# A change to a kernel

A Trainium2 kernel in Tile for eight cores. Each change is traced through the code before it is run; then its result is given, and at the end why.

## The inputs

From the reference program:

~~~python
D_MODEL = 1024
BATCH = 1
SEQ = 512
DEPTH = 1
PLE_DIM = 256
EPS = 1e-6
RET_HEADS = 4
RET_DK = 128
RET_DV = 128
RET_CHUNK = 128
SWA_HEADS = 8
SWA_KV_HEADS = 2
SWA_GROUP = SWA_HEADS // SWA_KV_HEADS
SWA_HD = 64
WINDOW = 128
N_GROUPS = 4
EXPERTS_PER_GROUP = 8
N_EXPERTS = N_GROUPS * EXPERTS_PER_GROUP
EXPERT_FF = 256
TOP_K = 2
RET_QK = RET_HEADS * RET_DK
RET_V = RET_HEADS * RET_DV
SWA_Q = SWA_HEADS * SWA_HD
SWA_KV = SWA_KV_HEADS * SWA_HD
IN_SPLITS = (RET_QK, RET_QK, RET_V, RET_V, SWA_Q, SWA_KV, SWA_KV, D_MODEL, D_MODEL)
IN_WIDTH = sum(IN_SPLITS)
kernel_name = "hybrid_retention_swa_hmoe_block"
_drawn_inputs = setup_float32
def setup_float32(seed: int = 0) -> dict:
    key = jax.random.key(0)
    ks = jax.random.split(key, 26)
    f32 = jnp.float32
    L = DEPTH
    def nrm(k, shape, scale):
        return jax.random.normal(k, shape, f32) * scale
    def gain(k, shape):
        return 1.0 + 0.02 * jax.random.normal(k, shape, f32)
    return dict(
        x=nrm(ks[0], (BATCH, SEQ, D_MODEL), 1.0),
        p=nrm(ks[1], (L, BATCH, SEQ, PLE_DIM), 1.0),
        mix_norm_g=gain(ks[2], (L, D_MODEL)),
        w_in=nrm(ks[3], (L, D_MODEL, IN_WIDTH), D_MODEL ** -0.5),
        ret_gn_g=gain(ks[4], (L, RET_V)),
        ret_gn_b=nrm(ks[5], (L, RET_V), 0.02),
        w_ret_o=nrm(ks[6], (L, RET_V, D_MODEL), RET_V ** -0.5),
        q_norm_g=gain(ks[7], (L, SWA_HD)),
        k_norm_g=gain(ks[8], (L, SWA_HD)),
        attn_sinks=nrm(ks[9], (L, SWA_HEADS), 0.5),
        w_swa_o=nrm(ks[10], (L, SWA_Q, D_MODEL), SWA_Q ** -0.5),
        w_out=nrm(ks[11], (L, D_MODEL, D_MODEL), D_MODEL ** -0.5),
        ffn_norm_g=gain(ks[12], (L, D_MODEL)),
        w_router_group=nrm(ks[13], (L, D_MODEL, N_GROUPS), D_MODEL ** -0.5),
        b_router_group=nrm(ks[14], (L, N_GROUPS), 0.01),
        w_router_expert=nrm(ks[15], (L, D_MODEL, N_EXPERTS), D_MODEL ** -0.5),
        b_router_expert=nrm(ks[16], (L, N_EXPERTS), 0.01),
        w_exp_gate=nrm(ks[17], (L, N_EXPERTS, D_MODEL, EXPERT_FF), D_MODEL ** -0.5),
        w_exp_up=nrm(ks[18], (L, N_EXPERTS, D_MODEL, EXPERT_FF), D_MODEL ** -0.5),
        w_exp_down=nrm(ks[19], (L, N_EXPERTS, EXPERT_FF, D_MODEL), EXPERT_FF ** -0.5),
        ple_gate_norm_g=gain(ks[20], (L, D_MODEL)),
        w_ple_gate=nrm(ks[21], (L, D_MODEL, D_MODEL), D_MODEL ** -0.5),
        w_ple=nrm(ks[22], (L, PLE_DIM, D_MODEL), PLE_DIM ** -0.5),
        ple_norm_g=gain(ks[23], (L, D_MODEL)),
    )
def setup_float32(seed=0):
    import zlib
    import numpy as np
    out = dict(_drawn_inputs(seed))
    spreads = {}
    factors = {'ret_gn_g': 3.476,
     'q_norm_g': 5.031,
     'k_norm_g': 5.143,
     'b_router_group': 10.976,
     'b_router_expert': 9.1,
     'ple_gate_norm_g': 23.318,
     'ple_norm_g': 20.236,
     'ret_gn_b': 4.873,
     'attn_sinks': 8.0,
     'ffn_norm_g': 2.869}
    for name, (base, spread) in spreads.items():
        noise = np.random.default_rng([zlib.crc32(name.encode()), seed]).standard_normal(out[name].shape)
        drawn = base * np.exp(spread * noise) if base else spread * noise
        out[name] = __import__('jax').numpy.asarray(drawn.astype(out[name].dtype))
    for name, factor in factors.items():
        out[name] = (out[name] * factor).astype(out[name].dtype)
    return out
def setup_inputs():
    return {k: jnp.asarray(v).astype(jnp.bfloat16) for k, v in setup_float32(0).items()}
~~~

## The kernel

This version passes the check below.

~~~python
import numpy as np
import concourse.bass as bass
import concourse.tile as tile
from concourse import mybir
F32 = mybir.dt.float32
F16 = mybir.dt.float16
BF = mybir.dt.bfloat16
ACT = mybir.ActivationFunctionType
OP = mybir.AluOpType
AX = mybir.AxisListType
GROUPS = [list(range(8))]
EPS = 1e-6
C = 64
def input_shard_spec():
    m = ("core_a", "core_b", "hbm")
    return {
        "p": (None, None, m, None),
        "w_exp_gate": (None, m, None, None),
        "w_exp_up": (None, m, None, None),
        "w_exp_down": (None, m, None, None),
    }
def _consts():
    i = np.arange(128)
    ident = np.eye(128, dtype=np.float16)
    h = np.arange(4, dtype=np.float64)
    lg = np.log1p(-np.exp2(-5.0 - h))
    d = np.arange(512)[None, :] - i[:, None]
    dec = np.where(d[None] >= 0, np.exp(np.maximum(d, 0)[None] * lg[:, None, None]), 0.0) * 128.0 ** -0.5
    rel = i[:, None] + 128 - np.arange(256)[None, :]
    inw = (rel >= 0) & (rel < 128)
    slopes = np.exp2(-8.0 * np.arange(1, 9) / 8)
    swab = np.where(inw[None], -slopes[:, None, None] * rel[None], -1e30)
    pair = ((i[:, None] % 64) == (i[None, :] % 64)).astype(np.float32) / 1024.0
    tri = ((i[:, None] < 64) & (i[:, None] < (i[None, :] % 64))).astype(np.float16)
    ones0 = np.repeat((i[:, None] < 64), 128, axis=1).astype(np.float16)
    iota1 = np.repeat(np.arange(1, C + 1)[None], 128, axis=0).astype(np.float16)
    c16 = np.concatenate([ident, tri, ones0, iota1], axis=1)
    return c16, pair, dec.astype(np.float16), swab.astype(np.float32)
class _Ordered:
    def __init__(self, tc, eng):
        self._tc, self._eng = tc, eng
    def __getattr__(self, name):
        f = getattr(self._eng, name)
        def call(*a, **k):
            i = f(*a, **k)
            self._tc.keep_in_program_order(i)
            return i
        return call
def kernel(tc, ins, outs):
    nc = tc.nc
    out = outs[0]
    V, S, G, PE = (_Ordered(tc, e) for e in (nc.vector, nc.scalar, nc.gpsimd, nc.tensor))
    SP = nc.sync
    c16_np, pair_np, dec_np, swab_np = _consts()
    c16_d = nc.inline_tensor(c16_np, name="c16c")
    pair_d = nc.inline_tensor(pair_np, name="pairc")
    dec_d = nc.inline_tensor(dec_np, name="decc")
    swab_d = nc.inline_tensor(swab_np, name="swabc")
    pid = nc.partition_id()
    from contextlib import ExitStack
    es = ExitStack()
    cst = es.enter_context(tc.sbuf_pool(name="cst", bufs=1))
    ps = es.enter_context(tc.psum_pool(name="ps", bufs=1))
    def T(shape, dt, name, **k):
        return cst.tile(shape, dt, name=name, **k)
    def PT(shape, dt, name, tag, bufs):
        return ps.tile(shape, dt, name=name, tag=tag, bufs=bufs)
    def mmp(name, shape=(128, 512)):
        return PT(list(shape), F32, name, "mm", 5)
    def tpp(name, shape=(128, 1024)):
        return PT(list(shape), F16, name, "tp", 2)
    def tpp2(name):
        return PT([128, 512], F32, name, "tp", 2)
    x2d = ins["x"][0]
    w2d = ins["w_in"][0]
    xt = [T([128, 1024], BF, f"xt{t}") for t in range(4)]
    wB = T([128, 8, 384], BF, "wB", tag="C8", bufs=1)
    wA = T([128, 8, 512], BF, "wA", tag="B8", bufs=1)
    c16 = T([128, 448], F16, "c16")
    gm8 = T([8, 128], BF, "gm8")
    qg = T([64, 2], BF, "qg")
    sink = T([128, 1], BF, "sink")
    swab = T([128, 256], F32, "swab")
    dec = T([128, 512], F16, "dec")
    gngb = T([128, 2, 64], BF, "gngb")
    xo = T([128, 512], BF, "xo")
    po = T([64, 256], BF, "po")
    pair = T([128, 128], F32, "pair")
    Wo = T([128, 8, 1024], BF, "Wo", tag="W16", bufs=1)
    Wout = T([128, 8, 1024], BF, "Wout")
    gfb = T([128, 512], BF, "gfb")
    gpb = T([128, 512], BF, "gpb")
    gp8 = T([8, 128], BF, "gp8")
    wr = T([128, 8, 36], BF, "wr")
    rb = T([128, 36], BF, "rb")
    wple = T([128, 2, 1024], BF, "wple")
    Wgu = T([128, 4, 8, 512], BF, "Wgu")
    Wd = T([128, 4, 2, 1024], BF, "Wd")
    mhalf = T([128, 8], F32, "mhalf")
    V.memset(mhalf[:], -0.5)
    warm = T([128, 8], F32, "warm")
    S.activation(warm[:], mhalf[:], ACT.Exp)
    wz = T([128, 512], F16, "wz")
    V.memset(wz[:], 0.0)
    dum = PT([128, 512], F32, "dum", "dum", 1)
    def keep_warm(n):
        for _ in range(n):
            PE.matmul(dum[:], wz[:, 0:128], wz[:], start=True, stop=True)
    keep_warm(9)
    wst = []
    def after(i, dep):
        tc.add_manual_dep(i.ins, dep.ins.name, mybir.DependencyInfo(mybir.DependencyClass.Sync, mybir.DependencyReason.DATA),
                          reason="weight stream order")
    def small(dst, src, **kw):
        i = SP.dma_start(out=dst, in_=src, **kw)
        tc.keep_in_program_order(i)
        return i
    def stream(dst, src, depth=4, gate=None):
        i = small(dst, src)
        if len(wst) >= depth:
            after(i, wst[-depth])
        if gate is not None:
            after(i, gate)
        wst.append(i)
    def wcol(dst, c0, c1, off, n):
        small(dst, w2d[:, c0:c1].rearrange("(k p) c -> p k c", p=128)[:, :, bass.ds(off, n)])
    small(xt[0][:], x2d[0:128, :])
    small(xt[1][:], x2d[128:256, :])
    small(c16[:], c16_d[:, :])
    small(gm8[:], ins["mix_norm_g"][0].rearrange("(k p) -> k p", p=128))
    small(xt[2][:], x2d[256:384, :])
    small(xt[3][:], x2d[384:512, :])
    wcol(wB[:, :, 192:256], 2048, 2560, pid * 64, 64)
    for i in range(2):
        wcol(wB[:, :, 256 + 64 * i:320 + 64 * i], 2560 + 128 * i, 2688 + 128 * i, (pid // 4) * 64, 64)
    for i in (1, 0):
        wcol(wA[:, :, 128 * i:128 + 128 * i], 512 * i, 512 * i + 512, (pid // 2) * 128, 128)
    small(qg[:, 0:1], ins["q_norm_g"][0].rearrange("(p o) -> p o", o=1))
    small(qg[:, 1:2], ins["k_norm_g"][0].rearrange("(p o) -> p o", o=1))
    small(sink[:], ins["attn_sinks"][0:1, bass.ds(pid, 1)].partition_broadcast(128))
    small(swab[:], swab_d[bass.ds(pid, 1), :, :].rearrange("a p f -> (a p) f"))
    small(dec[:], dec_d[bass.ds(pid // 2, 1), :, :].rearrange("a p f -> (a p) f"))
    wcol(wB[:, :, 64:128], 1024, 1536, pid * 64, 64)
    wcol(wB[:, :, 0:64], 1024, 1536, (pid // 2) * 128 + 64 - (pid % 2) * 64, 64)
    wcol(wB[:, :, 128:192], 1536, 2048, pid * 64, 64)
    for a, nm in enumerate(("ret_gn_g", "ret_gn_b")):
        small(gngb[:, a, :], ins[nm][0:1, bass.ds(pid * 64, 64)].partition_broadcast(128))
    wcol(wA[:, :, 256:512], 2816, 4864, pid * 256, 256)
    smalls = [(pair[:], pair_d[:, :])]
    for hh in range(2):
        smalls.append((xo[64 * hh:64 * hh + 64, :], x2d[bass.ds(pid * 64, 64), 512 * hh:512 * hh + 512]))
        smalls.append((gfb[64 * hh:64 * hh + 64, :], ins["ffn_norm_g"][0:1, 512 * hh:512 * hh + 512].partition_broadcast(64)))
    for lo, nm in ((64, "w_swa_o"), (0, "w_ret_o")):
        for i in range(4):
            stream(Wo[lo:lo + 64, 2 * i:2 * i + 2], ins[nm][0, 128 * i:128 * i + 128].rearrange("(s p) c -> p s c", p=64))
            if smalls:
                small(*smalls.pop(0))
    for k in range(8):
        stream(Wout[:, k], ins["w_out"][0, 128 * k:128 * k + 128, :])
    small(wr[:, :, 0:4], ins["w_router_group"][0].rearrange("(k p) c -> p k c", p=128))
    small(wr[:, :, 4:36], ins["w_router_expert"][0].rearrange("(k p) c -> p k c", p=128))
    small(rb[:, 0:4], ins["b_router_group"][0:1, :].partition_broadcast(128))
    small(rb[:, 4:36], ins["b_router_expert"][0:1, :].partition_broadcast(128))
    gu = [(e, i, a) for e in range(4) for i in range(2) for a in range(2)]
    def expert_gu(n, gate=None):
        for _ in range(n):
            e, i, a = gu.pop(0)
            nm = ("w_exp_gate", "w_exp_up")[a]
            stream(Wgu[:, e, 4 * i:4 * i + 4, 256 * a:256 * a + 256], ins[nm][0, e, 512 * i:512 * i + 512].rearrange("(k p) c -> p k c", p=128), 3, gate)
    expert_gu(2)
    ident = c16[:, 0:128]
    id2 = T([128, 128], F16, "id2")
    ident_bf = T([128, 128], BF, "ident_bf")
    tri = c16[:, 128:256]
    ones0 = c16[:, 256:384]
    iota1 = c16[:, 384:448]
    junk = T([128, 1024], F16, "junk")
    def rsqrt(dst, ms, n):
        G.tensor_tensor(out=dst, in0=ms, in1=mhalf[:, 0:n], op=OP.pow)
    def half_sum(parts, name, mul=1.0):
        pp = tpp2(name + "p")
        for n, part in enumerate(parts):
            PE.matmul(pp[:, 0:1], pair[:], part, start=(n == 0), stop=(n == len(parts) - 1))
        m_ = T([128, 1], F32, name + "m")
        V.tensor_scalar(m_[:], pp[:, 0:1], EPS, mul, OP.add, OP.mult)
        r_ = T([128, 1], F32, name + "r")
        rsqrt(r_[:], m_[:], 1)
        return r_, m_
    def sumsq(src, name):
        s_ = T([128, 1], F32, name + "s")
        S.activation(junk[:, 0:src.free_size()], src, ACT.Square, accum_out=s_[:])
        return s_[:]
    hT = T([128, 8, 512], F16, "hT", tag="A8", bufs=1)
    ss = T([128, 4], F32, "ss")
    ms = T([128, 4], F32, "ms")
    rs = T([128, 4], F32, "rs")
    gmF = T([128, 8], F32, "gmF")
    vS = T([128, 4, 64], F16, "vS")
    sqj = T([128, 4, 128], F32, "sqj")
    qk = T([128, 4, 128], F16, "qk")
    qss = T([128, 8], F32, "qss")
    qms = T([128, 8], F32, "qms")
    qrs = T([128, 8], F32, "qrs")
    qkT = T([64, 2, 512], F16, "qkT")
    qgs = T([64, 1], F32, "qgs")
    sinkf = T([128, 1], F32, "sinkf")
    zb = [mmp(f"zb{u}") for u in range(2)]
    def xsq(t):
        S.activation(junk[:], xt[t][:], ACT.Square, accum_out=ss[:, t:t + 1])
    def xrs(t):
        G.tensor_scalar(ms[:, t:t + 1], ss[:, t:t + 1], 1.0 / 1024, EPS, OP.mult, OP.add)
        rsqrt(rs[:, t:t + 1], ms[:, t:t + 1], 1)
    dg = [T([128, 128], F16, f"dg{t}") for t in range(4)]
    def xdg(t):
        V.tensor_scalar(dg[t][:], ident, rs[:, t:t + 1], None, OP.mult)
    def xtr(t):
        c0 = 0
        for g_, nk in enumerate((4, 2, 2)):
            pt = mmp(f"hTp{t}{g_}") if g_ < 2 else tpp2(f"hTp{t}{g_}")
            for k in range(nk):
                PE.matmul(pt[:, 128 * k:128 * k + 128], xt[t][:, 128 * (c0 + k):128 * (c0 + k) + 128], dg[t][:], start=True, stop=True)
            if g_ < 2:
                V.tensor_tensor(hT[:, c0:c0 + nk, 128 * t:128 * t + 128], pt[:, 0:128 * nk].rearrange("p (k c) -> p k c", k=nk),
                                gmF[:, c0:c0 + nk].unsqueeze(2).to_broadcast([128, nk, 128]), OP.mult)
            else:
                for k in range(nk):
                    S.mul(hT[:, c0 + k, 128 * t:128 * t + 128], pt[:, 128 * k:128 * k + 128], gmF[:, c0 + k:c0 + k + 1])
            c0 += nk
    def b1(t):
        zv = zb[t // 2][:, 192 * (t % 2):192 * (t % 2) + 192]
        for k in range(8):
            PE.matmul(zv, hT[:, k, 128 * t:128 * t + 128], wB[:, k, 192:384], start=(k == 0), stop=(k == 7))
    def qkn(u):
        zv = zb[u][:, 0:384].rearrange("p (t c) -> p t c", t=2)
        S.activation(sqj[:, 2 * u:2 * u + 2, :], zv[:, :, 0:128], ACT.Square)
        V.reduce_sum(qss[:, 4 * u:4 * u + 4], sqj[:, 2 * u:2 * u + 2, :].rearrange("p t (a c) -> p (t a) c", a=2), AX.X)
        V.tensor_scalar(qms[:, 4 * u:4 * u + 4], qss[:, 4 * u:4 * u + 4], 1.0 / 64, EPS, OP.mult, OP.add)
        rsqrt(qrs[:, 4 * u:4 * u + 4], qms[:, 4 * u:4 * u + 4], 4)
        S.copy(vS[:, 2 * u:2 * u + 2, :], zv[:, :, 128:192])
    def qkm(u):
        zv = zb[u][:, 0:384].rearrange("p (t c) -> p t c", t=2)
        for t in range(2):
            V.tensor_tensor(qk[:, 2 * u + t, :].rearrange("p (a c) -> p a c", a=2), zv[:, t, 0:128].rearrange("p (a c) -> p a c", a=2),
                            qrs[:, 4 * u + 2 * t:4 * u + 2 * t + 2].unsqueeze(2).to_broadcast([128, 2, 64]), OP.mult)
    for t in range(4):
        xsq(t)
    pgm = tpp2("pgm")
    PE.matmul(pgm[:, 0:8], gm8[:], ident[0:8, 0:8], start=True, stop=True)
    for t in range(4):
        xrs(t)
    xdg(0)
    V.tensor_copy(gmF[:], pgm[:, 0:8])
    xdg(1)
    xtr(0)
    keep_warm(1)
    xdg(2)
    xtr(1)
    keep_warm(1)
    xdg(3)
    xtr(2)
    keep_warm(1)
    xtr(3)
    V.tensor_copy(ident_bf[:], ident)
    V.tensor_scalar(id2[:], ident, 2.0, None, OP.mult)
    b1(0)
    b1(1)
    b1(2)
    b1(3)
    V.scalar_tensor_tensor(qgs[:], qg[:, 0:1], 0.125, qg[:, 1:2], OP.mult, OP.mult)
    V.tensor_copy(sinkf[:], sink[:])
    qkn(0)
    qkm(0)
    qkn(1)
    rqk = T([128, 2, 512], F16, "rqk")
    pqk = PT([64, 2, 512], F16, "pqk", "tp", 2)
    for a in (1, 0):
        u = 1 - a
        za = mmp(f"za{a}")
        for k in range(8):
            PE.matmul(za[:], wA[:, k, 128 * a:128 * a + 128], hT[:, k, :], start=(k == 0), stop=(k == 7))
        if u == 1:
            qkm(1)
        for t in (2 * u, 2 * u + 1):
            for b in range(2):
                PE.transpose(pqk[:, b, 128 * t:128 * t + 128], qk[:, t, 64 * b:64 * b + 64], ident)
        if u == 0:
            S.mul(qkT[:, 0, 0:256], pqk[:, 0, 0:256], qgs[:])
        else:
            V.tensor_scalar(qkT[:, 0, 256:512], pqk[:, 0, 256:512], qgs[:], None, OP.mult)
        V.tensor_copy(qkT[:, 1, 256 * u:256 * u + 256], pqk[:, 1, 256 * u:256 * u + 256])
        S.copy(rqk[:, a, :], za[:])
    sc = T([128, 4, 256], F32, "sc")
    pr = T([128, 4, 256], F16, "pr")
    mx = T([128, 4], F32, "mx")
    nmx = T([128, 4], F32, "nmx")
    den = T([128, 4], F32, "den")
    esk = T([128, 4], F32, "esk")
    rden = T([128, 4], F32, "rden")
    psc = [mmp(f"psc{i}") for i in range(2)]
    st = [T([128, 512 - 128 * J], F16, f"st{J}") for J in range(4)]
    vR = T([128, 4, 128], F16, "vR")
    sg = T([128, 4, 64], F32, "sg")
    sgA = T([128, 4, 64], F32, "sgA")
    sgB = T([128, 4, 64], F32, "sgB")
    th = T([128, 4, 64], F32, "th")
    def swa_sc(n):
        lo = 128 if n == 0 else 0
        pscn = psc[n % 2][:, 256 * (n // 2):256 * (n // 2) + 256]
        PE.matmul(pscn[:, lo:256], qkT[:, 0, 128 * n:128 * n + 128], qkT[:, 1, 128 * (n - 1) + lo:128 * n + 128],
                  start=True, stop=True)
        V.tensor_tensor_reduce(sc[:, n, lo:256], pscn[:, lo:256], swab[:, lo:256], 1.0, sinkf[:], OP.add, OP.max,
                               accum_out=mx[:, n:n + 1])
        G.tensor_scalar(nmx[:, n:n + 1], mx[:, n:n + 1], -1.0, None, OP.mult)
        S.activation(pr[:, n, lo:256], sc[:, n, lo:256], ACT.Exp, bias=nmx[:, n:n + 1], accum_out=den[:, n:n + 1])
    zcs = [None, None]
    def b2(t):
        if t % 2 == 0:
            zcs[t // 2] = mmp(f"zc{t // 2}")
        zv = zcs[t // 2][:, 192 * (t % 2):192 * (t % 2) + 192]
        for k in range(8):
            PE.matmul(zv, hT[:, k, 128 * t:128 * t + 128], wB[:, k, 0:192], start=(k == 0), stop=(k == 7))
    swa_sc(0)
    swa_sc(1)
    b2(0)
    swa_sc(2)
    swa_sc(3)
    S.activation(esk[:], nmx[:], ACT.Exp, bias=sinkf[:])
    for J in range(4):
        psj = mmp(f"psj{J}") if J < 3 else tpp2("psj3")
        PE.matmul(psj[:, 0:512 - 128 * J], rqk[:, 1, 128 * J:128 * J + 128], rqk[:, 0, 128 * J:512], start=True, stop=True)
        V.tensor_tensor(st[J][:], psj[:, 0:512 - 128 * J], dec[:, 0:512 - 128 * J], OP.mult)
    V.tensor_add(den[:], den[:], esk[:])
    V.reciprocal(rden[:], den[:])
    for n in range(4):
        lo = 128 if n == 0 else 0
        V.tensor_scalar(pr[:, n, lo:256], pr[:, n, lo:256], rden[:, n:n + 1], None, OP.mult)
    for u in range(2):
        for t in (2 * u, 2 * u + 1):
            if t > 0:
                b2(t)
        zv = zcs[u][:, 0:384].rearrange("p (t c) -> p t c", t=2)
        us = slice(2 * u, 2 * u + 2)
        S.copy(vR[:, us, :], zv[:, :, 0:128])
        S.activation(th[:, us, :], zv[:, :, 128:192], ACT.Tanh, scale=0.5)
        V.scalar_tensor_tensor(sg[:, us, :], th[:, us, :], 1.0, zv[:, :, 128:192], OP.add, OP.mult)
    oS = T([128, 512], F16, "oS")
    oRt = T([64, 512], F16, "oRt")
    rS = T([128, 8, 64], F16, "rS")
    rR = T([64, 8, 64], F16, "rR")
    gT = T([128, 2, 512], F16, "gT")
    gR = T([128, 8, 2, 64], F16, "gR")
    pT = T([128, 4, 2, 128], F16, "pT")
    ppT = tpp("ppT")
    ppv = ppT[:].rearrange("p (n b q) -> p n b q", n=4, b=2)
    bst = T([128, 4, 6], F32, "bst")
    mv = T([128, 4, 2], F32, "mv")
    gv = T([128, 4], F32, "gv")
    grs = T([128, 4], F32, "grs")
    yn = T([128, 4, 64], F32, "yn")
    yo = T([128, 4, 64], F16, "yo")
    py = [mmp(f"py{i}") for i in range(2)]
    def pyI(I):
        return py[I // 2][:, 128 * (I % 2):128 * (I % 2) + 128]
    for I in range(4):
        for J in range(I + 1):
            PE.matmul(pyI(I), st[J][:, 128 * (I - J):128 * (I - J) + 128], vR[:, J, :], start=(J == 0), stop=(J == I))
    for n in range(4):
        for b in range(2):
            if n == 0 and b == 0:
                continue
            PE.transpose(ppv[:, n, b, :], pr[:, n, 128 * b:128 * b + 128], ident)
    S.copy(pT[:, 0, 1, :], ppv[:, 0, 1, :])
    S.copy(pT[:, 1:4, :, :], ppv[:, 1:4, :, :])
    for u in range(2):
        us = slice(2 * u, 2 * u + 2)
        for I in (2 * u, 2 * u + 1):
            V.bn_stats(bst[:, I, :], pyI(I))
        if u == 0:
            V.scalar_tensor_tensor(sgA[:], sg[:], 0.5, gngb[:, 0, :].unsqueeze(1).to_broadcast([128, 4, 64]), OP.mult, OP.mult)
        for I in (2 * u, 2 * u + 1):
            V.bn_aggr(mv[:, I, :], bst[:, I, :])
        if u == 0:
            V.scalar_tensor_tensor(sgB[:], sg[:], 0.5, gngb[:, 1, :].unsqueeze(1).to_broadcast([128, 4, 64]), OP.mult, OP.mult)
        V.tensor_scalar(gv[:, us], mv[:, us, 1], EPS, None, OP.add)
        rsqrt(grs[:, us], gv[:, us], 2)
        for I in (2 * u, 2 * u + 1):
            V.scalar_tensor_tensor(yn[:, I, :], pyI(I)[:, 64:128], mv[:, I, 0:1], sgA[:, I, :], OP.subtract, OP.mult)
    for I in range(4):
        V.scalar_tensor_tensor(yo[:, I, :], yn[:, I, :], grs[:, I:I + 1], sgB[:, I, :], OP.mult, OP.add)
    zg = [mmp(f"zg{a}") for a in range(2)]
    def gate(a, ks):
        for k in ks:
            PE.matmul(zg[a][:], wA[:, k, 256 + 128 * a:384 + 128 * a], hT[:, k, :], start=(k == 0), stop=(k == 7))
    gate(0, range(4))
    pos_ = mmp("pos_")
    for n in range(4):
        bs = [1] if n == 0 else [0, 1]
        for b in bs:
            PE.matmul(pos_[64:128, 128 * n:128 * n + 128], vS[:, n - 1 + b, :], pT[:, n, b, :], start=(b == bs[0]), stop=(b == 1))
    S.copy(oS[64:128, :], pos_[64:128, :])
    cc1 = tc.collective(replica_groups=GROUPS, shared_outs=[rS[64:128], rR[:], gR[:]], sems=3)
    cc = cc1.__enter__()
    incS = cc.remote_dma_broadcast_einops(rS[64:128], oS[64:128, :].rearrange("p (s t) -> p s t", s=8), remote_sem=cc.sems[0],
                                          rearrange="R p S t -> S p R t")
    pyT = PT([64, 512], F16, "pyT", "tp", 2)
    gate(0, range(4, 8))
    S.activation(gT[:, 0, :], zg[0][:], ACT.Tanh, scale=0.5)
    for I in range(4):
        PE.transpose(pyT[:, 128 * I:128 * I + 128], yo[:, I, :], ident)
    S.copy(oRt[:, 0:256], pyT[:, 0:256])
    V.tensor_copy(oRt[:, 256:512], pyT[:, 256:512])
    incR = cc.remote_dma_broadcast_einops(rR[:], oRt[:].rearrange("p (s t) -> p s t", s=8), remote_sem=cc.sems[1],
                                          rearrange="R p S t -> S p R t")
    gate(1, range(4))
    rso, mso = half_sum([sumsq(xo[:], "xo")], "xo")
    isq = T([128, 1], F32, "isq")
    V.tensor_mul(isq[:], rso[:], mso[:])
    rsoh = T([128, 1], F32, "rsoh")
    V.tensor_scalar(rsoh[:], rso[:], 0.5, None, OP.mult)
    gate(1, range(4, 8))
    gT1 = S.activation(gT[:, 1, :], zg[1][:], ACT.Tanh, scale=0.5)
    expert_gu(7, gT1)
    incG = cc.remote_dma_broadcast_einops(gR[:], gT[:].rearrange("p a (s t) -> p a s t", s=8), remote_sem=cc.sems[2],
                                          rearrange="R p a S t -> S p R a t")
    cc.wait_inc(cc.sems[0], incS, acquire=[rS[64:128]])
    cc.wait_inc(cc.sems[1], incR, acquire=[rR[:]])
    cc.wait_inc(cc.sems[2], incG, acquire=[gR[:]])
    cc1.__exit__(None, None, None)
    ypr = []
    for cc_ in range(2):
        yr, ys = mmp(f"yr{cc_}"), mmp(f"ys{cc_}")
        ypr.append((yr, ys))
        for c in range(4):
            for s in range(8):
                PE.matmul(yr[:, 64 * c:64 * c + 64], Wo[0:64, s, 512 * cc_ + 128 * c:512 * cc_ + 128 * c + 128], rR[:, s, :], start=(s == 0), stop=(s == 7))
                PE.matmul(ys[:, 64 * c:64 * c + 64], Wo[64:128, s, 512 * cc_ + 128 * c:512 * cc_ + 128 * c + 128], rS[64:128, s, :], start=(s == 0), stop=(s == 7))
    m1 = T([128, 8, 64], F32, "m1")
    m2 = T([128, 8, 64], F32, "m2")
    mT = T([128, 8, 64], F16, "mT")
    for cc_ in range(2):
        cs = slice(4 * cc_, 4 * cc_ + 4)
        V.scalar_tensor_tensor(m1[:, cs], gR[:, 2 * cc_:2 * cc_ + 2].rearrange("p r a t -> p (r a) t"), 1.0,
                               ypr[cc_][0][:, 0:256].rearrange("p (c t) -> p c t", c=4), OP.add, OP.mult)
        V.scalar_tensor_tensor(m2[:, cs], gR[:, 4 + 2 * cc_:6 + 2 * cc_].rearrange("p r a t -> p (r a) t"), 1.0,
                               ypr[cc_][1][:, 0:256].rearrange("p (c t) -> p c t", c=4), OP.add, OP.mult)
        V.tensor_add(mT[:, cs], m1[:, cs], m2[:, cs])
    px = mmp("px")
    for hh in range(2):
        PE.matmul(px[64 * hh:64 * hh + 64, :], id2[:, 64 * hh:64 * hh + 64], xo[:], start=True, stop=False)
    for k in range(8):
        for hh in range(2):
            PE.matmul(px[64 * hh:64 * hh + 64, :], mT[:, k, :], Wout[:, k, 512 * hh:512 * hh + 512], start=False, stop=(k == 7))
    keep_warm(3)
    h1 = T([128, 512], F16, "h1")
    V.scalar_tensor_tensor(h1[:], px[:], rsoh[:], gfb[:], OP.mult, OP.mult)
    x1 = T([128, 512], F32, "x1")
    x1r = T([128, 512], F32, "x1r")
    hall = T([128, 8, 512], F16, "hall", tag="A8", bufs=1)
    msk = T([128, 8, 4], F16, "msk")
    cmy = T([128, 8, 5], F16, "cmy")
    cc2 = tc.collective(replica_groups=GROUPS, shared_outs=[hall[:], msk[:], cmy[:]], sems=3)
    cc = cc2.__enter__()
    incH = cc.remote_dma_broadcast_einops(hall[:], h1[:], remote_sem=cc.sems[0], repeat="R p f -> S p R f")
    x1s = T([128, 1], F32, "x1s")
    S.activation(junk[:, 0:512], px[:], ACT.Square, scale=0.5, accum_out=x1s[:])
    ph = tpp("ph", (128, 512))
    for j in range(4):
        PE.transpose(ph[:, 128 * j:128 * j + 128], h1[:, 128 * j:128 * j + 128], ident)
    h1T = T([128, 4, 2, 64], F16, "h1T")
    S.copy(h1T[:], ph[:].rearrange("p (j h t) -> p j h t", j=4, h=2))
    rx1, _ = half_sum([x1s[:]], "nx1")
    rp = T([128, 1], F32, "rp")
    V.tensor_mul(rp[:], rx1[:], isq[:])
    plg = mmp("plg")
    n_ = 0
    for hh in range(2):
        for j in range(4):
            for d in range(2):
                PE.matmul(plg[64 * d:64 * d + 64, 0:36], h1T[:, j, hh, :], wr[:, 4 * hh + j, :], start=(n_ == 0), stop=(n_ == 7))
            n_ += 1
    keep_warm(8)
    lgt = T([128, 36], F32, "lgt")
    V.scalar_tensor_tensor(lgt[:], plg[:, 0:36], rp[:], rb[:], OP.mult, OP.add)
    ngm = T([128, 1], F32, "ngm")
    V.reduce_max(ngm[:], lgt[:, 0:4], AX.X)
    gm = T([128, 4], F32, "gm")
    V.tensor_scalar(gm[:], lgt[:, 0:4], ngm[:], -1e30, OP.is_lt, OP.mult)
    el = T([128, 4, 8], F32, "el")
    V.tensor_add(el[:], lgt[:, 4:36].rearrange("p (g e) -> p g e", g=4), gm[:].unsqueeze(2).to_broadcast([128, 4, 8]))
    top = T([128, 8], F32, "top")
    elf = el[:].rearrange("p g e -> p (g e)")
    V.max(top[:], elf)
    mown = T([128, 8, 4], F16, "mown")
    mowni = V.tensor_scalar(mown[:].rearrange("p s e -> p (s e)"), elf, top[:, 1:2], None, OP.is_ge)
    incM = cc.remote_dma_broadcast_einops(msk[:], mown[:], remote_sem=cc.sems[1], rearrange="R p S e -> S p R e")
    expert_gu(len(gu), mowni)
    for e in range(4):
        for i in range(2):
            stream(Wd[:, e, i], ins["w_exp_down"][0, e, 128 * i:128 * i + 128, :])
    small(po[:], ins["p"][0, 0])
    for k in range(2):
        stream(wple[:, k], ins["w_ple"][0, 128 * k:128 * k + 128, :])
    for hh in range(2):
        small(gpb[64 * hh:64 * hh + 64, :], ins["ple_norm_g"][0:1, 512 * hh:512 * hh + 512].partition_broadcast(64))
    small(gp8[:], ins["ple_gate_norm_g"][0].rearrange("(k p) -> k p", p=128))
    Wpg = T([128, 8, 1024], BF, "Wpg", tag="W16", bufs=1)
    for k in range(8):
        stream(Wpg[:, k], ins["w_ple_gate"][0, 128 * k:128 * k + 128, :], 2)
    gsh = T([128, 4], F32, "gsh")
    V.tensor_scalar(gsh[:], lgt[:, 0:4], ngm[:], None, OP.subtract)
    ge = T([128, 4], F32, "ge")
    gsum = T([128, 1], F32, "gsum")
    S.activation(ge[:], gsh[:], ACT.Exp, accum_out=gsum[:])
    nv1 = T([128, 1], F32, "nv1")
    V.tensor_scalar(nv1[:], top[:, 0:1], -1.0, None, OP.mult)
    ex = T([128, 32], F32, "ex")
    S.activation(ex[:], elf, ACT.Exp, bias=nv1[:])
    cu = T([128, 32], F32, "cu")
    csum = T([128, 1], F32, "csum")
    V.scalar_tensor_tensor(cu[:], elf, top[:, 1:2], ex[:], OP.is_ge, OP.mult, accum_out=csum[:])
    cf = T([128, 1], F32, "cf")
    V.tensor_mul(cf[:], csum[:], gsum[:])
    S.mul(x1[:], px[:], 0.5)
    S.mul(x1r[:], x1[:], rx1[:])
    cc.wait_inc(cc.sems[1], incM, acquire=[msk[:]])
    ppos = mmp("ppos")
    PE.matmul(ppos[:, 0:32], tri, msk[:], start=True, stop=False)
    for r in range(7):
        PE.matmul(ppos[:, 4 * (r + 1):32].rearrange("p (r e) -> p r e", e=4), ones0,
                  msk[:, r, :].unsqueeze(1).to_broadcast([128, 7 - r, 4]), start=False, stop=(r == 6))
    posm = T([128, 8, 4], F16, "posm")
    posi = V.scalar_tensor_tensor(posm[:], ppos[:, 0:32].rearrange("p (r e) -> p r e", e=4), 1.0, msk[:], OP.add, OP.mult)
    P = T([128, 8, 4, C], F16, "P")
    keep_warm(2)
    def build(r):
        V.tensor_tensor(P[:, r], posm[:, r].unsqueeze(2).to_broadcast([128, 4, C]),
                        iota1.unsqueeze(1).to_broadcast([128, 4, C]), OP.is_equal)
    build(0)
    build(1)
    V.reciprocal(cf[:], cf[:])
    comb = T([128, 8, 5], F16, "comb")
    V.tensor_scalar(comb[:, :, 0:4], cu[:].rearrange("p (s e) -> p s e", s=8), cf[:], None, OP.mult)
    combi = V.tensor_copy(comb[:, :, 4], rp[:].to_broadcast([128, 8]))
    incC = cc.remote_dma_broadcast_einops(cmy[:], comb[:], remote_sem=cc.sems[2], rearrange="R p S e -> S p R e")
    cc.wait_inc(cc.sems[0], incH, acquire=[hall[:]])
    cc.wait_inc(cc.sems[2], incC, acquire=[cmy[:]])
    cc2.__exit__(None, None, None)
    for r in range(2, 8):
        build(r)
    eps2 = T([128, 1], F32, "eps2")
    V.scalar_tensor_tensor(eps2[:], rx1[:], EPS, rx1[:], OP.mult, OP.mult)
    XT = T([128, 8, 4 * C], F16, "XT")
    pd_ = [mmp(f"pdx{i}") for i in range(4)]
    for r in range(8):
        for j in range(4):
            for hh in range(2):
                PE.matmul(pd_[2 * hh + j // 2][:, 256 * (j % 2):256 * (j % 2) + 256], hall[64 * hh:64 * hh + 64, r, 128 * j:128 * j + 128],
                          P[64 * hh:64 * hh + 64, r].rearrange("p e c -> p (e c)"), start=(r == 0 and j % 2 == 0), stop=(r == 7 and j % 2 == 1))
    for jj in range(2):
        S.copy(XT[:, 2 * jj:2 * jj + 2, :], pd_[jj][:].rearrange("p (j c) -> p j c", j=2))
        V.tensor_copy(XT[:, 4 + 2 * jj:6 + 2 * jj, :], pd_[2 + jj][:].rearrange("p (j c) -> p j c", j=2))
    wsl = T([128, 2], F32, "wsl")
    rsl = T([128, 2], F32, "rsl")
    rsq = T([128, 2], F32, "rsq")
    PTs = T([128, 2, 512], F16, "PTs")
    for pp_ in range(2):
        pw = tpp2(f"pw{pp_}")
        for r in range(8):
            PE.matmul(pw[:, 0:5], P[0:64, r, 2 * pp_:2 * pp_ + 2, :].rearrange("p e c -> p (e c)"), cmy[0:64, r, :], start=(r == 0), stop=(r == 7))
        V.tensor_scalar(rsl[:, pp_:pp_ + 1], pw[:, 4:5], 0.5, None, OP.mult)
        V.scalar_tensor_tensor(rsq[:, pp_:pp_ + 1], rsl[:, pp_:pp_ + 1], 4.0, rsl[:, pp_:pp_ + 1], OP.mult, OP.mult)
        V.tensor_scalar(wsl[0:64, pp_:pp_ + 1], pw[0:64, 2 * pp_:2 * pp_ + 1], 0.5, None, OP.mult)
        V.tensor_scalar(wsl[64:128, pp_:pp_ + 1], pw[64:128, 2 * pp_ + 1:2 * pp_ + 2], 0.5, None, OP.mult)
    Ye = T([128, 2, 1024], F16, "Ye")
    pgs = [mmp(f"pg{q}") for q in range(2)]
    hid = [T([128, 256], F16, f"hid{q}") for q in range(2)]
    phT = []
    def up(q, ks):
        for k in ks:
            for u in range(2):
                e = 2 * q + u
                PE.matmul(pgs[q][64 * u:64 * u + 64, :], XT[:, k, C * e:C * e + C], Wgu[:, e, k, :], start=(k == 0), stop=(k == 7))
    def act(q):
        tg = T([128, 256], F32, f"tg{q}")
        S.activation(tg[:], pgs[q][:, 0:256], ACT.Tanh, scale=rsl[:, q:q + 1])
        sgl = T([128, 256], F32, f"sgl{q}")
        V.scalar_tensor_tensor(sgl[:], tg[:], 1.0, pgs[q][:, 0:256], OP.add, OP.mult)
        V.scalar_tensor_tensor(hid[q][:], sgl[:], rsq[:, q:q + 1], pgs[q][:, 256:512], OP.mult, OP.mult)
    def hidtr(q):
        ph_ = tpp(f"phT{q}", (128, 256))
        for f in range(2):
            PE.transpose(ph_[:, 128 * f:128 * f + 128], hid[q][:, 128 * f:128 * f + 128], ident)
        hidT = T([128, 2, 128], F16, f"hidT{q}")
        V.tensor_copy(hidT[:], ph_[:].rearrange("p (f s) -> p f s", f=2))
        return hidT
    up(0, (0, 1, 4, 5, 2, 3, 6, 7))
    act(0)
    for pp_ in range(2):
        pPT = tpp(f"pPT{pp_}", (128, 512))
        for r in range(8):
            PE.transpose(pPT[:, 64 * r:64 * r + 64], P[0:64, r, 2 * pp_:2 * pp_ + 2, :].rearrange("p e c -> p (e c)"), ident[0:64, 0:64])
        S.copy(PTs[:, pp_, :], pPT[:])
    up(1, (0, 1, 4, 5))
    hidTs = [hidtr(0)]
    up(1, (2, 3, 6, 7))
    act(1)
    ysb_t = T([128, 4, 8, 128], F16, "ysb", tag="B8", bufs=1)
    yrc_t = T([128, 4, 8, 128], F16, "yrc", tag="C8", bufs=1)
    ysb = [ysb_t[:, g] for g in range(4)]
    yrc = [yrc_t[:, g] for g in range(4)]
    pc0 = []
    def comb_mm(pc, g, rg_, q):
        for r in range(4):
            for hh in range(2):
                PE.matmul(pc[64 * hh:64 * hh + 64, 128 * r:128 * r + 128], PTs[:, q, 256 * rg_ + 64 * r:256 * rg_ + 64 * r + 64],
                          Ye[:, q, 512 * hh + 128 * g:512 * hh + 128 * g + 128], start=(q == 0 and r == 0), stop=(q == 1 and r == 3))
    for q in range(2):
        if q == 1:
            hidTs.append(hidtr(1))
            for rg_ in range(2):
                pc0.append(mmp(f"pc0{rg_}"))
                comb_mm(pc0[rg_], 0, rg_, 0)
        hidT = hidTs[q]
        for n in range(2):
            pd = mmp(f"pd{q}{n}")
            for f in range(2):
                for u in range(2):
                    PE.matmul(pd[64 * u:64 * u + 64, :], hidT[:, f, 64 * u:64 * u + 64], Wd[:, 2 * q + u, f, 512 * n:512 * n + 512], start=(f == 0), stop=(f == 1))
            if n == 0 or q == 0:
                S.mul(Ye[:, q, 512 * n:512 * n + 512], pd[:], wsl[:, q:q + 1])
            else:
                V.tensor_scalar(Ye[:, q, 512:1024], pd[:], wsl[:, q:q + 1], None, OP.mult)
    cc3 = tc.collective(replica_groups=GROUPS, shared_outs=yrc, sems=4)
    cc = cc3.__enter__()
    incs = []
    for g in range(4):
        for rg_ in range(2):
            if g == 0:
                pc = pc0[rg_]
            else:
                pc = mmp(f"pc{g}{rg_}")
                comb_mm(pc, g, rg_, 0)
            comb_mm(pc, g, rg_, 1)
            dst = ysb[g][:, 4 * rg_:4 * rg_ + 4, :]
            src = pc[:].rearrange("p (r c) -> p r c", r=4)
            if rg_ == 0:
                S.copy(dst, src)
            else:
                V.tensor_copy(dst, src)
        incs.append(cc.remote_dma_broadcast_einops(yrc[g], ysb[g], remote_sem=cc.sems[g], rearrange="R p S f -> S p R f"))
    keep_warm(2)
    pgp = tpp2("pgp")
    PE.matmul(pgp[:, 0:8], gp8[:], ident[0:8, 0:8], start=True, stop=True)
    gpF = T([128, 8], F32, "gpF")
    V.tensor_copy(gpF[:], pgp[:, 0:8])
    for g in range(4):
        cc.wait_inc(cc.sems[g], incs[g], acquire=[yrc[g]])
    cc3.__exit__(None, None, None)
    x2 = T([128, 512], F32, "x2")
    x2h = T([128, 512], F16, "x2h")
    x2T = T([128, 4, 2, 64], F16, "x2T")
    psum_y = [mmp(f"psum_y{b}") for b in range(2)]
    pgt = [mmp(f"pgt{b}") for b in range(2)]
    sq2 = []
    def x2sum(b):
        cs = slice(256 * b, 256 * b + 256)
        for g in range(2):
            for r in range(8):
                PE.matmul(psum_y[b][:, 128 * g:128 * g + 128], ident, yrc[2 * b + g][:, r, :], start=(r == 0), stop=(r == 7))
        V.scalar_tensor_tensor(x2h[:, cs], psum_y[b][:, 0:256], rx1[:], x1r[:, cs], OP.mult, OP.add)
        sq2.append(sumsq(x2h[:, cs], f"x2{b}"))
    def x2tr(b):
        px2 = tpp(f"px2{b}", (128, 256))
        for j in range(2):
            PE.transpose(px2[:, 128 * j:128 * j + 128], x2h[:, 256 * b + 128 * j:256 * b + 128 * j + 128], ident)
        for hh in range(2):
            V.tensor_tensor(x2T[:, 2 * b:2 * b + 2, hh, :], px2[:].rearrange("p (j h t) -> p j h t", j=2, h=2)[:, :, hh, :],
                            gpF[:, 4 * hh + 2 * b:4 * hh + 2 * b + 2].unsqueeze(2).to_broadcast([128, 2, 64]), OP.mult)
    tf = T([128, 512], F32, "tf")
    fo = [T([128, 256], BF, f"fo{b}") for b in range(2)]
    fall_t = T([128, 2, 8, 256], BF, "fall", tag="A8", bufs=1)
    fall = [fall_t[:, b] for b in range(2)]
    def gate2(kk):
        for b in range(2):
            n_ = 0
            for hs in range(2):
                for j in (2 * kk, 2 * kk + 1):
                    for hh in range(2):
                        PE.matmul(pgt[b][64 * hh:64 * hh + 64, 0:256], x2T[:, j, hs, :], Wpg[:, 4 * hs + j, 512 * hh + 256 * b:512 * hh + 256 * b + 256],
                                  start=(kk == 0 and n_ == 0), stop=(kk == 1 and n_ == 3))
                    n_ += 1
    x2sum(0)
    x2sum(1)
    pTt = T([128, 2, 64], BF, "pTt")
    ppp = PT([128, 2, 64], BF, "ppp", "tp", 2)
    for k in range(2):
        PE.transpose(ppp[:, k, :], po[:, 128 * k:128 * k + 128], ident_bf[0:64, 0:64])
    S.copy(pTt[:], ppp[:])
    pple = mmp("pple")
    for k in range(2):
        for hh in range(2):
            PE.matmul(pple[64 * hh:64 * hh + 64, :], pTt[:, k, :], wple[:, k, 512 * hh:512 * hh + 512], start=(k == 0), stop=(k == 1))
    x2tr(0)
    gate2(0)
    rple, _ = half_sum([sumsq(pple[:], "ple")], "ple", 4.0)
    pleh = T([128, 512], F32, "pleh")
    V.scalar_tensor_tensor(pleh[:], pple[:], rple[:], gpb[:], OP.mult, OP.mult)
    x2tr(1)
    pp2 = tpp2("pp2")
    for n, part in enumerate(sq2):
        PE.matmul(pp2[:, 0:1], pair[:], part, start=(n == 0), stop=(n == 1))
    m2s = T([128, 1], F32, "m2s")
    V.tensor_scalar(m2s[:], pp2[:, 0:1], eps2[:], 4.0, OP.add, OP.mult)
    rg2 = T([128, 1], F32, "rg2")
    rsqrt(rg2[:], m2s[:], 1)
    gate2(1)
    for b in range(2):
        cs = slice(256 * b, 256 * b + 256)
        V.tensor_add(x2[:, cs], psum_y[b][:, 0:256], x1[:, cs])
    cc4 = tc.collective(replica_groups=GROUPS, shared_outs=[fall[0], fall[1]], sems=2)
    cc = cc4.__enter__()
    incs = []
    for b in range(2):
        cs = slice(256 * b, 256 * b + 256)
        S.activation(tf[:, cs], pgt[b][:, 0:256], ACT.Tanh, scale=rg2[:])
        V.scalar_tensor_tensor(tf[:, cs], tf[:, cs], 1.0, pleh[:, cs], OP.add, OP.mult)
        V.tensor_add(fo[b][:], tf[:, cs], x2[:, cs])
        incs.append(cc.remote_dma_broadcast_einops(fall[b], fo[b][:], remote_sem=cc.sems[b], repeat="R p f -> S p R f"))
    for b in range(2):
        cc.wait_inc(cc.sems[b], incs[b], acquire=[fall[b]])
    cc4.__exit__(None, None, None)
    for b in range(2):
        for hh in range(2):
            (SP if hh == 0 else nc.scalar).dma_start(out=out[0].rearrange("(r t) d -> t r d", t=64)[:, :, 512 * hh + 256 * b:512 * hh + 256 * b + 256],
                                             in_=fall[b][64 * hh:64 * hh + 64, :, :])
    es.close()
~~~

## The check

Each version is built for the chip and then run in the instruction-level simulator with its race detector on. The run must end, and the outputs must be finite and agree with the reference within bounds. A version can fail by a data race, a semaphore race, a deadlock, NaN or inf, wrong values, a read of memory that it has not written, or a refusal by the build. The simulator fills memory that was never written with NaN and refuses most reads of bytes that still belong to an earlier tile. Tile gives a tile its slot at its first write; tiles of one tag take their slots in the order in which the code first writes them, while other ready work may be reordered; a deadlock over slots is found when the kernel is built.

## Change 1, to the kernel above

~~~diff
--- before.py
+++ after.py
@@ -2,6 +2,8 @@
 import concourse.bass as bass
 import concourse.tile as tile
 from concourse import mybir
+from concourse.libnrt import PhysicalAddress, logical_to_physical_core_id
+from concourse.replica_groups import get_dma_mask_from_physical
 F32 = mybir.dt.float32
 F16 = mybir.dt.float16
 BF = mybir.dt.bfloat16
@@ -498,14 +500,16 @@
         for i in range(2):
             stream(Wd[:, e, i], ins["w_exp_down"][0, e, 128 * i:128 * i + 128, :])
     small(po[:], ins["p"][0, 0])
+    small(gp8[:], ins["ple_gate_norm_g"][0].rearrange("(k p) -> k p", p=128))
     for k in range(2):
         stream(wple[:, k], ins["w_ple"][0, 128 * k:128 * k + 128, :])
     for hh in range(2):
         small(gpb[64 * hh:64 * hh + 64, :], ins["ple_norm_g"][0:1, 512 * hh:512 * hh + 512].partition_broadcast(64))
-    small(gp8[:], ins["ple_gate_norm_g"][0].rearrange("(k p) -> k p", p=128))
     Wpg = T([128, 8, 1024], BF, "Wpg", tag="W16", bufs=1)
-    for k in range(8):
-        stream(Wpg[:, k], ins["w_ple_gate"][0, 128 * k:128 * k + 128, :], 2)
+    def load_pg(ks, gate=None):
+        for k in ks:
+            stream(Wpg[:, k], ins["w_ple_gate"][0, 128 * k:128 * k + 128, :], 4, gate)
+    load_pg((0, 4, 1, 5))
     gsh = T([128, 4], F32, "gsh")
     V.tensor_scalar(gsh[:], lgt[:, 0:4], ngm[:], None, OP.subtract)
     ge = T([128, 4], F32, "ge")
@@ -602,57 +606,73 @@
         S.copy(PTs[:, pp_, :], pPT[:])
     up(1, (0, 1, 4, 5))
     hidTs = [hidtr(0)]
+    pTt = T([128, 2, 64], BF, "pTt")
     up(1, (2, 3, 6, 7))
     act(1)
+    ppp = PT([128, 2, 64], BF, "ppp", "tp", 2)
+    for k in range(2):
+        PE.transpose(ppp[:, k, :], po[:, 128 * k:128 * k + 128], ident_bf[0:64, 0:64])
+    S.copy(pTt[:], ppp[:])
+    pgp = tpp2("pgp")
+    PE.matmul(pgp[:, 0:8], gp8[:], ident[0:8, 0:8], start=True, stop=True)
+    gpF = T([128, 8], F32, "gpF")
+    V.tensor_copy(gpF[:], pgp[:, 0:8])
     ysb_t = T([128, 4, 8, 128], F16, "ysb", tag="B8", bufs=1)
     yrc_t = T([128, 4, 8, 128], F16, "yrc", tag="C8", bufs=1)
     ysb = [ysb_t[:, g] for g in range(4)]
     yrc = [yrc_t[:, g] for g in range(4)]
-    pc0 = []
-    def comb_mm(pc, g, rg_, q):
+    pcs = [[None, None] for _ in range(4)]
+    def comb_mm(g, rg_, q):
+        if q == 0:
+            pcs[g][rg_] = mmp(f"pc{g}{rg_}")
+        pc = pcs[g][rg_]
         for r in range(4):
             for hh in range(2):
                 PE.matmul(pc[64 * hh:64 * hh + 64, 128 * r:128 * r + 128], PTs[:, q, 256 * rg_ + 64 * r:256 * rg_ + 64 * r + 64],
                           Ye[:, q, 512 * hh + 128 * g:512 * hh + 128 * g + 128], start=(q == 0 and r == 0), stop=(q == 1 and r == 3))
-    for q in range(2):
-        if q == 1:
-            hidTs.append(hidtr(1))
-            for rg_ in range(2):
-                pc0.append(mmp(f"pc0{rg_}"))
-                comb_mm(pc0[rg_], 0, rg_, 0)
-        hidT = hidTs[q]
-        for n in range(2):
-            pd = mmp(f"pd{q}{n}")
-            for f in range(2):
-                for u in range(2):
-                    PE.matmul(pd[64 * u:64 * u + 64, :], hidT[:, f, 64 * u:64 * u + 64], Wd[:, 2 * q + u, f, 512 * n:512 * n + 512], start=(f == 0), stop=(f == 1))
-            if n == 0 or q == 0:
-                S.mul(Ye[:, q, 512 * n:512 * n + 512], pd[:], wsl[:, q:q + 1])
-            else:
-                V.tensor_scalar(Ye[:, q, 512:1024], pd[:], wsl[:, q:q + 1], None, OP.mult)
+    def halves(ap, m):
+        return ap.rearrange("p (h c) -> p h c", h=2)[:, :, 256 * m:256 * m + 256]
+    def down(q, m):
+        pd = mmp(f"pd{q}{m}")
+        for f in range(2):
+            for u in range(2):
+                PE.matmul(pd[64 * u:64 * u + 64, :], hidTs[q][:, f, 64 * u:64 * u + 64], halves(Wd[:, 2 * q + u, f, :], m), start=(f == 0), stop=(f == 1))
+        if m == 0:
+            S.mul(halves(Ye[:, q, :], m), pd[:].rearrange("p (h c) -> p h c", h=2), wsl[:, q:q + 1])
+        else:
+            V.tensor_scalar(halves(Ye[:, q, :], m), pd[:].rearrange("p (h c) -> p h c", h=2), wsl[:, q:q + 1], None, OP.mult)
+    down(0, 0)
+    down(0, 1)
+    hidTs.append(hidtr(1))
+    comb_mm(0, 0, 0)
+    comb_mm(0, 1, 0)
+    down(1, 0)
+    down(1, 1)
+    comb_mm(1, 0, 0)
     cc3 = tc.collective(replica_groups=GROUPS, shared_outs=yrc, sems=4)
     cc = cc3.__enter__()
     incs = []
     for g in range(4):
         for rg_ in range(2):
-            if g == 0:
-                pc = pc0[rg_]
-            else:
-                pc = mmp(f"pc{g}{rg_}")
-                comb_mm(pc, g, rg_, 0)
-            comb_mm(pc, g, rg_, 1)
+            if g > 1 or (g, rg_) == (1, 1):
+                comb_mm(g, rg_, 0)
+            comb_mm(g, rg_, 1)
             dst = ysb[g][:, 4 * rg_:4 * rg_ + 4, :]
-            src = pc[:].rearrange("p (r c) -> p r c", r=4)
+            src = pcs[g][rg_][:].rearrange("p (r c) -> p r c", r=4)
             if rg_ == 0:
                 S.copy(dst, src)
             else:
-                V.tensor_copy(dst, src)
+                ylast = V.tensor_copy(dst, src)
         incs.append(cc.remote_dma_broadcast_einops(yrc[g], ysb[g], remote_sem=cc.sems[g], rearrange="R p S f -> S p R f"))
+    load_pg((2, 6, 3, 7), ylast)
+    pple = mmp("pple")
+    for k in range(2):
+        for hh in range(2):
+            PE.matmul(pple[64 * hh:64 * hh + 64, :], pTt[:, k, :], wple[:, k, 512 * hh:512 * hh + 512], start=(k == 0), stop=(k == 1))
+    rple, _ = half_sum([sumsq(pple[:], "ple")], "ple", 4.0)
     keep_warm(2)
-    pgp = tpp2("pgp")
-    PE.matmul(pgp[:, 0:8], gp8[:], ident[0:8, 0:8], start=True, stop=True)
-    gpF = T([128, 8], F32, "gpF")
-    V.tensor_copy(gpF[:], pgp[:, 0:8])
+    pleh = T([128, 512], F32, "pleh")
+    V.scalar_tensor_tensor(pleh[:], pple[:], rple[:], gpb[:], OP.mult, OP.mult)
     for g in range(4):
         cc.wait_inc(cc.sems[g], incs[g], acquire=[yrc[g]])
     cc3.__exit__(None, None, None)
@@ -662,20 +682,19 @@
     psum_y = [mmp(f"psum_y{b}") for b in range(2)]
     pgt = [mmp(f"pgt{b}") for b in range(2)]
     sq2 = []
-    def x2sum(b):
+    def x2sum(b, g):
+        for r in range(8):
+            PE.matmul(psum_y[b][:, 128 * g:128 * g + 128], ident, yrc[2 * b + g][:, r, :], start=(r == 0), stop=(r == 7))
+    def x2nrm(b):
         cs = slice(256 * b, 256 * b + 256)
-        for g in range(2):
-            for r in range(8):
-                PE.matmul(psum_y[b][:, 128 * g:128 * g + 128], ident, yrc[2 * b + g][:, r, :], start=(r == 0), stop=(r == 7))
         V.scalar_tensor_tensor(x2h[:, cs], psum_y[b][:, 0:256], rx1[:], x1r[:, cs], OP.mult, OP.add)
         sq2.append(sumsq(x2h[:, cs], f"x2{b}"))
     def x2tr(b):
         px2 = tpp(f"px2{b}", (128, 256))
         for j in range(2):
             PE.transpose(px2[:, 128 * j:128 * j + 128], x2h[:, 256 * b + 128 * j:256 * b + 128 * j + 128], ident)
-        for hh in range(2):
-            V.tensor_tensor(x2T[:, 2 * b:2 * b + 2, hh, :], px2[:].rearrange("p (j h t) -> p j h t", j=2, h=2)[:, :, hh, :],
-                            gpF[:, 4 * hh + 2 * b:4 * hh + 2 * b + 2].unsqueeze(2).to_broadcast([128, 2, 64]), OP.mult)
+        V.tensor_tensor(x2T[:, 2 * b:2 * b + 2], px2[:].rearrange("p (j h t) -> p j h t", j=2, h=2),
+                        gpF[:].rearrange("p (h j) -> p j h", h=2)[:, 2 * b:2 * b + 2].unsqueeze(3).to_broadcast([128, 2, 2, 64]), OP.mult)
     tf = T([128, 512], F32, "tf")
     fo = [T([128, 256], BF, f"fo{b}") for b in range(2)]
     fall_t = T([128, 2, 8, 256], BF, "fall", tag="A8", bufs=1)
@@ -689,22 +708,14 @@
                         PE.matmul(pgt[b][64 * hh:64 * hh + 64, 0:256], x2T[:, j, hs, :], Wpg[:, 4 * hs + j, 512 * hh + 256 * b:512 * hh + 256 * b + 256],
                                   start=(kk == 0 and n_ == 0), stop=(kk == 1 and n_ == 3))
                     n_ += 1
-    x2sum(0)
-    x2sum(1)
-    pTt = T([128, 2, 64], BF, "pTt")
-    ppp = PT([128, 2, 64], BF, "ppp", "tp", 2)
-    for k in range(2):
-        PE.transpose(ppp[:, k, :], po[:, 128 * k:128 * k + 128], ident_bf[0:64, 0:64])
-    S.copy(pTt[:], ppp[:])
-    pple = mmp("pple")
-    for k in range(2):
-        for hh in range(2):
-            PE.matmul(pple[64 * hh:64 * hh + 64, :], pTt[:, k, :], wple[:, k, 512 * hh:512 * hh + 512], start=(k == 0), stop=(k == 1))
+    x2sum(0, 0)
+    x2sum(0, 1)
+    x2nrm(0)
+    x2sum(1, 0)
     x2tr(0)
+    x2sum(1, 1)
+    x2nrm(1)
     gate2(0)
-    rple, _ = half_sum([sumsq(pple[:], "ple")], "ple", 4.0)
-    pleh = T([128, 512], F32, "pleh")
-    V.scalar_tensor_tensor(pleh[:], pple[:], rple[:], gpb[:], OP.mult, OP.mult)
     x2tr(1)
     pp2 = tpp2("pp2")
     for n, part in enumerate(sq2):
@@ -717,18 +728,24 @@
     for b in range(2):
         cs = slice(256 * b, 256 * b + 256)
         V.tensor_add(x2[:, cs], psum_y[b][:, 0:256], x1[:, cs])
-    cc4 = tc.collective(replica_groups=GROUPS, shared_outs=[fall[0], fall[1]], sems=2)
-    cc = cc4.__enter__()
-    incs = []
     for b in range(2):
         cs = slice(256 * b, 256 * b + 256)
         S.activation(tf[:, cs], pgt[b][:, 0:256], ACT.Tanh, scale=rg2[:])
         V.scalar_tensor_tensor(tf[:, cs], tf[:, cs], 1.0, pleh[:, cs], OP.add, OP.mult)
         V.tensor_add(fo[b][:], tf[:, cs], x2[:, cs])
-        incs.append(cc.remote_dma_broadcast_einops(fall[b], fo[b][:], remote_sem=cc.sems[b], repeat="R p f -> S p R f"))
-    for b in range(2):
-        cc.wait_inc(cc.sems[b], incs[b], acquire=[fall[b]])
-    cc4.__exit__(None, None, None)
+    with tc.collective(replica_groups=GROUPS, shared_outs=[fall[0], fall[1]], sems=2) as cc:
+        for arm in tc.SwitchCoreId([mybir.EngineType.Pool], n=128):
+            r0 = arm.logical - arm.logical % 8
+            me = arm.logical % 8
+            def core(r):
+                return PhysicalAddress.from_phys(logical_to_physical_core_id(r0 + r, arm.node_id_4), node_id=arm.node_id_4)
+            masks = [get_dma_mask_from_physical(core(r).phys, core(0).phys) for r in range(8)]
+            for b in range(2):
+                cc.remote_dma(fall[b][:, me, :], fo[b][:], remote_sem=cc.sems[b], pid=core(0).pnc, routing_id=core(0).rid,
+                              dma_engine_mask=masks[me])
+            if me == 0:
+                for b in range(2):
+                    cc.wait_inc(cc.sems[b], sum(bin(m).count("1") for m in masks), acquire=[fall[b]])
     for b in range(2):
         for hh in range(2):
             (SP if hh == 0 else nc.scalar).dma_start(out=out[0].rearrange("(r t) d -> t r d", t=64)[:, :, 512 * hh + 256 * b:512 * hh + 256 * b + 256],
~~~

### Trace

1. Hunks in order.
 (a) Three new imports for physical core addresses and DMA masks.
 (b) The `gp8` load moves ahead of `wple`. `Wpg` is loaded in two batches, `load_pg((0, 4, 1, 5))` now and four more slices later, with depth 4 instead of 2; tag `W16`.
 (c) `pTt`, `ppp`, `pgp` and `gpF` move before the down projection (tag "tp", two slots). `down(q, m)` splits by interleaved column halves, and `comb_mm` allocates `pc{g}{rg_}` (tag "mm", five slots).
 (d) `load_pg((2, 6, 3, 7), ylast)`, `pple`, `rple` and `pleh` move before the waits of `cc3`.
 (e) `x2sum` is split by `g`, and the VectorE multiply of `x2tr` becomes one instruction per `b`.
 (f) `cc4` no longer broadcasts: inside `tc.SwitchCoreId` each core sends `fo[b]` to core 0, and only core 0 waits. The output DMAs below are untouched.

2. Loads. The first batch writes k = 0, 4, 1, 5 and the second k = 2, 6, 3, 7. `gate2(kk)` reads `Wpg[:, 4 * hs + j]`: for kk = 0, j is 0 or 1, giving 0, 1, 4, 5; for kk = 1, 2, 3, 6, 7. All eight slices are written before their readers in the code. The first write needs the `W16` slot of `Wo`, whose last readers are the `yr`/`ys` matmuls, far earlier on PE. `ylast` is the copy for g = 3, rg_ = 1, which needs no part of `Wpg`. Behind it on SP stand only the final output DMAs, so the gate cannot form a cycle.

3. Are `po`, `gp8`, `wple` and `gpb` written before their earlier readers? All four are issued before `load_pg` is first called, under the same names. `ident_bf` is written just after `xtr(3)`. The transpose of `po[:, 128k:128k+128]` with a 64 by 64 identity gives [128, 64], the shape of `ppp[:, k, :]`. Written before use in each case.

4. "tp" slots in first-write order: `phT0`, `ppp`, `pgp`, `phT1`, `plep`, `px20`, `px21`, `pp2`. `phT0` ends at the copy to `hidT0`, `ppp` at `S.copy(pTt...)`, `pgp` at the copy to `gpF`. Each evacuation depends only on its own PE work and on earlier S or V work. `phT1` needs `hid[1]` from `act(1)`, which stands before all of these. Two slots are enough.

5. "mm" slots. `pg0` and `pg1` end in `act(0)` and `act(1)`. Then come `pd00`, `pd01` (freed by S.mul and V.tensor_scalar), `pc00`, `pc01`, `pd10`, `pd11`, `pc10`. At the peak `pc00`, `pc01`, `pd10`, `pd11` and `pc10` are live: exactly five. In the loop, (0,0) and (0,1) run only q = 1, (1,0) likewise, and (1,1) allocates `pc11` after earlier tiles have been copied. The last trip, (3,1), allocates `pc31` with earlier ones draining through S and V. `pple`, `psum_y0`, `psum_y1`, `pgt0` and `pgt1` make five again, and `pple` ends at `pleh`. No slot cycle arises.

6. `down`: `halves(..., m)` selects columns 256m to 256m+255 and 512+256m to 512+256m+255. The moving operand is [128, 2, 256] and the output 512 columns; a 3-D moving operand with a 2-D output already occurs at `PE.matmul(ppos[:, 0:32], tri, msk[:], ...)`. The `Ye` write uses the same halves. `comb_mm` for g = 0 and 1 reads columns 128g and 512+128g, inside m = 0; g = 2 and 3 read inside m = 1. Both halves of q = 0 are issued before its first comb, and both of q = 1 before any q = 1 comb. In a comb bank `start` at q = 0, r = 0 clears each 64-row half's quadrants, r = 1 to 3 overwrite where bits are clear, and q = 1 adds; another group's start lands in another bank. The values are the old ones.

7. `x2tr`: the output is [128, 2, 2, 64] in (j, h, t) order; `gpF` viewed as "p (h j) -> p j h" takes column 4h + j, as the removed loop did. One input is in PSUM and one in SBUF, which VectorE allows. Three free dimensions are used; the Trainium skill's SBUF page describes a 4-D operand layout, and its DVE operand page speaks of 3-D patterns for this form without saying whether the partition counts. The SBUF page's separate channel count suggests it does not. This is a small build risk.

8. Split sums: `x2sum(0,0)`, `(0,1)`, `x2nrm(0)`, `(1,0)`, `x2tr(0)`, `(1,1)`, `x2nrm(1)`. In `psum_y1`, group g = 1 starts after g = 0 has finished all eight adds, so clearing its bits loses nothing. `pp2` reads `sq2` after both entries exist.

9. `cc4`: who writes `fall` on each core? Every arm issues `cc.remote_dma(fall[b][:, me, :], fo[b][:], ..., pid=core(0).pnc, routing_id=core(0).rid, ...)`. The destination core is 0 for every `me`. On core 0, eight senders fill `fall[b][:, 0..7, :]` and the wait asks for the sum of mask bit counts over all eight senders. If each selected engine posts one increment per DMA, the total is met only when all eight have landed. The body of `remote_dma` is left out, so that count is not settled here. The two values of b use separate semaphores.

10. Now core 3. me = 3, so it sends two blocks to core 0 and `if me == 0:` gives it no wait. No core targets core 3. `repeat="R p f -> S p R f"`, which used to fill its `fall`, has gone, and its two `wait_inc` calls with `acquire=[fall[b]]` went with it. Nothing local writes `fall_t` either.

11. Is there a guard on the reader? The final loop `for b in range(2): for hh in range(2):` with `in_=fall[b][64 * hh:64 * hh + 64, :, :]` stands outside the `with` and outside any test of the core. So cores 1 to 7 each run four output DMAs over all of `fall`, 8 blocks by 256 columns. `fall_t` has tag "A8", whose slot last held `hall` and before it `hT`. On those cores the bytes are `hall`'s old contents or are marked unwritten. The check refuses a read of either kind. If the bytes were let through, the result in those cores' `out` would be stale `hall` words read as bf16, which are wrong values.

12. Is the send from core 3 safe against core 0's old use of the slot? The bytes are declared in `shared_outs`; the ready handshake lies in `tc.collective`, whose body is left out. It is not the deciding point.

13. Weighing. Hunks (b) to (e) keep slots, indices and values. The finding is in (f): seven of eight cores read a `fall` that nothing wrote on them, on every schedule, with no condition around the DMA. Escape would need `shared_outs` to count as written everywhere and only core 0's output to be compared; the printed lines show neither. Wrong values come second, the mask count third. The forecast is a refused read of bytes unwritten or still another tile's, at the output DMAs of cores 1 to 7.

Verdict before the run: it reads memory that it has not written, or goes out of bounds (chance of passing: 30 in 100).

### Result

The version read memory that it had not written, or went out of bounds.

~~~text
concourse.bass_interp.WorkerFailure: Worker process crashed during simulation: 2 (exit code 1), 8 (exit code 1)
Worker 2 raised RuntimeError: Attempt to read data for sbuf tensor fall_1303 (id: 152) accessed memory that's potentially conflicting with
- hall_768 (line 67, id: 97)
(The other workers' errors are in this exception's `raised`, and on stderr.)
~~~

## Trying a fix

Steps 10 and 11 found it: worker 2 reads `fall_1303` (id 152) over bytes of `hall_768` (id 97), the earlier "A8" tile. The repair must let only the core that receives `fall` read it, so the output DMAs belong in the `me == 0` arm, after its waits.

~~~diff
--- before.py
+++ after.py
@@ -747,7 +747,7 @@
                 for b in range(2):
                     cc.wait_inc(cc.sems[b], sum(bin(m).count("1") for m in masks), acquire=[fall[b]])
-    for b in range(2):
-        for hh in range(2):
-            (SP if hh == 0 else nc.scalar).dma_start(out=out[0].rearrange("(r t) d -> t r d", t=64)[:, :, 512 * hh + 256 * b:512 * hh + 256 * b + 256],
-                                             in_=fall[b][64 * hh:64 * hh + 64, :, :])
+                for b in range(2):
+                    for hh in range(2):
+                        nc.gpsimd.dma_start(out=out[0].rearrange("(r t) d -> t r d", t=64)[:, :, 512 * hh + 256 * b:512 * hh + 256 * b + 256],
+                                            in_=fall[b][64 * hh:64 * hh + 64, :, :])
     es.close()
~~~

Only core 0 now reads `fall`, and inside its arm each read waits for that arm's count. The DMAs use Pool, the one engine named in `SwitchCoreId`. Cores 1 to 7 leave `out` unwritten, so the version fails if their outputs are compared too; that is the main risk. The mask count and a local DMA inside an arm are smaller ones. Passing is slightly likelier than not. Chance of passing: 56 in 100.

The patched version passed the check.

The run confirms that `fall` read on core 0 alone is accepted; the patched version was not run on a chip. The patch cures the fault. It gives up the SP and scalar issue of the output DMAs, now all on Pool, and `out` on cores 1 to 7, which the check likely does not compare. "The repair must let only the core that receives `fall` read it" is too strong: pushing to every core would also serve, undoing part (f).

## Why change 1 failed

The deciding rule comes from the stated check: most reads of bytes that still belong to an earlier tile are refused, as the output DMAs' reads of `fall` were here. Before the change, the push with `repeat="R p f -> S p R f"` filled `fall` on all eight cores, which protected the output loop.

Here a `wait_inc` only announces a count, for which later reads of the tile in its `acquire=` wait. On the arms without one the join pads it, so a read after the join goes ahead with nothing landed.

On a chip (not run) cores 1 to 7 would store stale words, while core 0's blocks still arrive.

The trace in hindsight. Steps 10 and 11 decided it.

Step 4 is false in "`act(1)`, which stands before all of these": `phT0` is first written in `hidTs = [hidtr(0)]`, ahead of `act(1)`. The two-slot finding survives.

Step 11 left open unwritten bytes or old ones; the message settles it for the old ones. The build doubt in step 7 is settled, since this version reached simulation. Steps 9 and 12 rested on left-out bodies of `remote_dma` and `tc.collective`; the patched version keeps that send and wait, and the check accepts them. Step 13's condition that only core 0's output be compared likely holds, but did not save the version, because the read itself is refused.

To carry over. When a push to all cores becomes a push to one, list every later reader of the destination and check that each core running it still has those bytes written under that tile, above all where the tile reuses a tag's slot.
